# A change to a kernel

A Trainium2 kernel in raw Bass. Each change is traced through the code before it is run; then its result is given, and at the end why.

## The inputs

From the reference program:

~~~python
D_MODEL = 1024
BATCH = 1
SEQ = 256
DEPTH = 1
DEC_BATCH = 8
DEC_SEQ = 8
PAST_LEN = 2048
PAGE_SIZE = 128
N_MEM = 256
D_A = D_MODEL // 2
CONV_A = 3
D_B = D_MODEL // 2
CONV_B = 31
N_XHEADS = 4
XHEAD_DIM = D_MODEL // 8
D_X = N_XHEADS * XHEAD_DIM
N_BRANCH = 3
D_IN = 3 * D_A + 2 * D_B + D_X + N_BRANCH * D_MODEL
N_EXPERTS = 32
TOP_K = 4
D_FF = D_MODEL
SWIGLU_LIMIT = 7.0
SWIGLU_ALPHA = 1.702
MOE_BLOCK = 128
EPS = 1e-5
kernel_name = 'hybrid_gatedconv_conformer_memxattn_moe_step'
_drawn_inputs = setup_inputs
def setup_inputs(seed: int = 0) -> dict:
    key = jax.random.key(seed)
    ks = jax.random.split(key, 40)
    D = D_MODEL
    L = DEPTH
    def nrm(k, shape, scale):
        return scale * jax.random.normal(k, shape, jnp.float32)
    return {
        'x_prompt': nrm(ks[0], (BATCH, SEQ, D), 1.0),
        'x_sample': nrm(ks[1], (DEC_BATCH, DEC_SEQ, D), 1.0),
        'mem_prompt': nrm(ks[2], (BATCH, N_MEM, D), 1.0),
        'state_conv_a': nrm(ks[3], (L, DEC_BATCH, CONV_A - 1, D_A), 1.0),
        'state_conv_b': nrm(ks[4], (L, DEC_BATCH, CONV_B - 1, D_B), 0.5),
        'cache_mem_k': nrm(ks[5], (L, DEC_BATCH, N_MEM, N_XHEADS, XHEAD_DIM), 1.0),
        'cache_mem_v': nrm(ks[6], (L, DEC_BATCH, N_MEM, N_XHEADS, XHEAD_DIM), 1.0),
        'norm_mix': 1.0 + nrm(ks[7], (L, D), 0.02),
        'w_in': nrm(ks[8], (L, D, D_IN), D ** -0.5),
        'w_conv_a': nrm(ks[9], (L, CONV_A, D_A), CONV_A ** -0.5),
        'w_out_a': nrm(ks[10], (L, D_A, D), D_A ** -0.5),
        'w_conv_b': nrm(ks[11], (L, CONV_B, D_B), CONV_B ** -0.5),
        'b_conv_b': nrm(ks[12], (L, D_B), 0.02),
        'ln_conv_b_g': 1.0 + nrm(ks[13], (L, D_B), 0.02),
        'ln_conv_b_b': nrm(ks[14], (L, D_B), 0.02),
        'w_out_b': nrm(ks[15], (L, D_B, D), D_B ** -0.5),
        'norm_mem': 1.0 + nrm(ks[16], (L, D), 0.02),
        'w_mem_kv': nrm(ks[17], (L, D, 2 * D_X), D ** -0.5),
        'w_out_x': nrm(ks[18], (L, D_X, D), D_X ** -0.5),
        'w_o': nrm(ks[19], (L, D, D), D ** -0.5),
        'norm_ffn': 1.0 + nrm(ks[20], (L, D), 0.02),
        'w_router': nrm(ks[21], (L, D, N_EXPERTS), D ** -0.5),
        'b_router': nrm(ks[22], (L, N_EXPERTS), 0.01),
        'w_gu': nrm(ks[23], (L, N_EXPERTS, D, 2 * D_FF), D ** -0.5),
        'b_gu': nrm(ks[24], (L, N_EXPERTS, 2 * D_FF), 0.01),
        'w_dn': nrm(ks[25], (L, N_EXPERTS, D_FF, D), D_FF ** -0.5),
        'b_dn': nrm(ks[26], (L, N_EXPERTS, D), 0.01),
        'norm_final': 1.0 + nrm(ks[27], (D,), 0.02),
    }
def setup_inputs(seed=0):
    import zlib
    import numpy as np
    out = dict(_drawn_inputs(seed))
    spreads = {}
    factors = {'ln_conv_b_b': 2.735,
     'norm_mem': 2.854,
     'b_router': 3.011,
     'b_gu': 8.0,
     'b_dn': 8.0,
     'norm_final': 9.64,
     'ln_conv_b_g': 2.717}
    for name, (base, spread) in spreads.items():
        noise = np.random.default_rng([zlib.crc32(name.encode()), seed]).standard_normal(out[name].shape)
        drawn = base * np.exp(spread * noise) if base else spread * noise
        out[name] = __import__('jax').numpy.asarray(drawn.astype(out[name].dtype))
    for name, factor in factors.items():
        out[name] = (out[name] * factor).astype(out[name].dtype)
    return out
~~~

## The kernel

This version passes the check below. Parts that the changes do not touch are left out, as marked.

~~~python
import concourse.bass as bass
from concourse import mybir
from contextlib import ExitStack
F32 = mybir.dt.float32
I32 = mybir.dt.int32
U32 = mybir.dt.uint32
ALU = mybir.AluOpType
ACT = mybir.ActivationFunctionType
AX = mybir.AxisListType
P = 128
D = 1024
KT = D // P
SEQ = 256
NS, LS = 8, 8
T = SEQ + NS * LS
TT = 3
ROWS = [P, P, T - 2 * P]
# ... lines 18 to 22 left out
NE, TOPK = 32, 4
# ... lines 24 to 26 left out
WIN, BLK = 128, 64
WINDOWS = -(-T // WIN)
RING = 8
# ... lines 30 to 33 left out
CHUNKS = ["val", "gate", "c", "h", "k", "v", "q", "b",
# ... lines 35 to 38 left out
ZCOL = {"b": 0, "c": 512, "h": 1024, "val": 1536, "gate": 2048, "q": 2560,
        "gA0": 3072, "gA1": 3584, "gB0": 4096, "gB1": 4608, "gX0": 5120, "gX1": 5632}
CPE = 6
STREAM = [(0, c) for c in range(4)]
# ... lines 43 to 48 stand in the diff
    return n % SLOTS
def arrived(n):
    return 16 * (n // SLOTS + 1)
PLACES = [(NMIX + i) % SLOTS for i in range(4)] + [SLOTS, SLOTS + 1] + [(NMIX + i) % SLOTS for i in (4, 5)]
BONUS = AT[(0, 3)]
RINGED = [m for m in range(NCH) if m != BONUS]
# ... lines 55 to 72 stand in the diff
def program(nc, a, o, ctx):
    def sb(name, shape, dt=F32):
        return ctx.enter_context(nc.sbuf_tensor(name, shape, dt))
    def sem(name):
        return ctx.enter_context(nc.semaphore(name))
    ring = sb("ring", [P, SLOTS, 4096])
    XX = sb("XX", [P, 2 * TT, D])
    X, XN = XX[:, 0:TT, :], XX[:, TT:2 * TT, :]
    arena = sb("arena", [P, 19872])
    PS = ctx.enter_context(nc.psum_tensor("PS", [P, 8, 512], F32))
    def view(at, *dims):
        n = 1
        for d in dims:
            n *= d
        v = arena[:, at:at + n]
        names = "abcdef"[:len(dims)]
        if len(dims) > 1:
            v = v.rearrange(f"p ({' '.join(names)}) -> p {' '.join(names)}",
                            **{names[i]: dims[i] for i in range(1, len(dims))})
        return v
# ... lines 93 to 124 left out
    xT = view(8192, KT, WIN)
# ... lines 126 to 130 left out
    R = view(9480, TT, NE)
    EX = view(9576, TT, NE)
    R8 = view(9672, TT, 8)
# ... lines 134 to 140 stand in the diff
    maxf = view(9856, 2)
    maxi = view(9858, 2).bitcast(I32)
    gsel = view(9860, TT, TOPK)
    gden = view(9872, TT)
    gates = view(9876, TT, TOPK)
    GD = XN[:, 1, T:T + 2 * TT * NE].rearrange("p (t h e) -> p t h e", t=TT, h=2)
    hits = view(9984, TOPK, NE)
    rowdest = view(10112, NE)
# ... lines 149 to 158 left out
    GT = XN[:, 1, 0:T]
    bdn = XN[:, 1, 512:D]
# ... lines 161 to 164 left out
    XG = [view(15328, D), view(18400, D)]
    Zs = view(16352, 2, 512)
# ... lines 167 to 173 stand in the diff
    before = sb("before", [P, P])
    iota_e = sb("iota_e", [P, NE])
    iota_r = sb("iota_r", [P, NE])
    iota_s = sb("iota_s", [P, WIN])
# ... lines 178 to 185 left out
    ss = sb("ss", [P, 8])
    rstd = sb("rstd", [P, 8])
# ... lines 188 to 200 left out
        sem(s) for s in ("nmix_in", "mem_in", "small_in", "state_in", "x_again"))
    low_in = [sem(f"low_in{i}") for i in range(RING - SLOTS)]
    keys_in = [sem(f"keys_in{i}") for i in range(4)]
    outs, consts = sem("outs"), sem("consts")
# ... lines 205 to 214 left out
        sem(s) for s in ("mean_done", "centred", "squared", "var_done", "ln_std", "ln_scaled", "branchB"))
# ... lines 216 to 218 left out
    kts_done, kts_read = sem("kts_done"), sem("kts_read")
    y_done, gated, merged_ready, wo_done, x2_ready = (
        sem(s) for s in ("y_done", "gated", "merged_ready", "wo_done", "x2_ready"))
    ffn_sq, ffn_normed, ht_done, ht_read, logits_done = (
        sem(s) for s in ("ffn_sq", "ffn_normed", "ht_done", "ht_read", "logits_done"))
    top_ready, exp4, masks_ready, pos_done, cnt_done, cnt_ready, hot_ready = (
# ... lines 225 to 238 stand in the diff
    y_rows = nc.dram_tensor("y_rows", (TOPK * T, D), F32, kind="Internal").ap()
    y_half = y_rows.rearrange("r (h c) -> (r h) c", h=2)
# ... lines 241 to 254 left out
    def moe_ring(m, k):
        return room(moe_slot(m)).rearrange("p (k n) -> p k n", k=k)
# ... lines 257 to 262 stand in the diff
        return PS[:, 2 + half, 0:256].rearrange("p (k t) -> p k t", k=4)
    def moe_loaded(m):
# ... lines 265 to 271 stand in the diff
    @block.sync
    def _(sp):
        sp.dma_start(X[:, 0, :], x_p[:, 0, :]).then_inc(x_rows[0], 16)
        sp.dma_start(X[:, 1, :], x_p[:, 1, :]).then_inc(x_rows[1], 16)
        sp.dma_start(X[0:ROWS[2], 2, :], x_s).then_inc(x_rows[2], 16)
# ... lines 277 to 299 left out
        for i, b in enumerate("ABX"):
            used_up |= {f"g{b}0": (y_done, 8 * i + 4), f"g{b}1": (y_done, 8 * i + 8), f"o{b}": (y_done, 8 * i + 8)}
        for n in range(NMIX):
# ... lines 303 to 308 stand in the diff
                    sp.dma_start(o[name][0, 0].rearrange("(t p) h d -> p t (h d)", p=P), kvn[:, :, i, :]) \
# ... lines 310 to 321 left out
        def expert_chunk(m):
            e, c = STREAM[m]
            if c < 4:
                return sp.dma_start(moe_ring(m, 2), wgu[e, :, 2 * c:2 * c + 2, :])
            return sp.dma_start(moe_ring(m, 4), wdn[e, c - 4])
        def free(v, m):
            name, per_window, count = consumed(m)
            sp.wait_ge(main[name], per_window * v + count)
        def bonus_part(i):
            return sp.dma_start(spare[i], wgu[0, :, 6 + i, :])
        for i in range(RING):
            m = RINGED[i]
            if moe_slot(m) < SLOTS:
                sp.wait_ge(*used_up[CHUNKS[NMIX - SLOTS + (i if i < 4 else i - 2)]])
# ... lines 336 to 338 left out
            expert_chunk(m).then_inc(moe_loaded(m), 16)
# ... lines 340 to 349 stand in the diff
            sp.wait_ge(main["actT_ready"], NE * w)
            sp.wait_ge(main["dn_done"], NE * w)
# ... lines 352 to 374 stand in the diff
            sp.dma_start(y_p[:, tt, :], final[:, tt, :]).then_inc(outs, 16)
        sp.wait_ge(fin_out, 3)
        sp.dma_start(o["y_sample"].rearrange("s l d -> (s l) d"), final[0:ROWS[2], 2, :]).then_inc(outs, 16)
        sp.wait_ge(outs, 16 * 10)
    @block.gpsimd
    def _(pool):
# ... lines 381 to 384 left out
        nc.gpsimd.memset(ones[:], 1.0).then_inc(consts, 1)
        pool.wait_ge(consts, 1)
        nc.gpsimd.affine_select(out=ident[:], in_=ident[:], compare_op=ALU.not_equal, fill=1.0, base=0,
                                pattern=[[-1, P]], channel_multiplier=1).then_inc(consts, 1)
        nc.gpsimd.affine_select(out=before[:], in_=before[:], compare_op=ALU.is_gt, fill=0.0, base=0,
# ... lines 390 to 400 stand in the diff
            pool.wait_ge(z_read, j + 1)
            t = tmp[:, j % 2, :]
            nc.gpsimd.tensor_tensor(dst_p, dst_p, t[:, 0:SEQ], ALU.mult)
# ... lines 404 to 423 left out
        def scatter(v, e):
            pool.wait_ge(main["zs_ready"], NE * v + e + 1)
            for b in range(2):
                nc.gpsimd.indirect_dma_start(
                    out=y_half, out_offset=bass.IndirectOffsetOnAxis(ap=ZI[min(v, 1)][:, b, e:e + 1], axis=0),
                    in_=Zs[:, b, :], in_offset=None,
                    bounds_check=2 * TOPK * T - 1, oob_is_err=False).then_inc(main["scattered"], 16)
        def window(v):
            pool.wait_ge(main["tg_ready"], v + 1)
            if v:
# ... lines 434 to 445 stand in the diff
        window(0)
# ... lines 447 to 452 stand in the diff
                pool.nop()
            pool.nop()
        pool.nop()
    @block.scalar
    def _(act):
# ... lines 458 to 465 left out
        def link(ins):
            chain[0] += 1
            ins.then_inc(act_chain, 1)
            act.wait_ge(act_chain, chain[0])
        act.wait_ge(consts, 1)
        nc.scalar.activation(ss[:, 7:8], eps[:], ACT.Sqrt)
        for tt in range(TT):
# ... lines 473 to 477 left out
        for tt in range(TT):
# ... lines 479 to 538 left out
        for i, (dst, n) in enumerate(((outB[:, 0], 4 * PADB), (outB[:, 1], 4 * PADB), (outBp, PADB),
                                      (outA, NS * PADA), (outAp, PADA))):
# ... lines 541 to 624 left out
        def keep_rows(tt):
            rows = h_rows[tt * P:tt * P + ROWS[tt], :]
# ... lines 627 to 651 left out
        def move_tokens(v, e):
# ... lines 653 to 659 left out
            nc.scalar.activation(xT[:].rearrange("p k t -> p (k t)"), PS[:, 6:8, :].rearrange("p a b -> p (a b)"),
# ... lines 661 to 688 stand in the diff
        nc.scalar.activation(xT[:, 4:8, :].rearrange("p k t -> p (k t)"), PS[:, 1, :], ACT.Copy) \
            .then_inc(main["xT_ready"], 1)
        for tt in range(TT):
            r = ROWS[tt]
            act.wait_ge(top_ready, tt + 1)
            nc.scalar.activation(EX[0:r, tt, :], L[0:r, tt, :], ACT.Exp, bias=ss[0:r, 4 + tt:5 + tt]).then_inc(exp4, 1)
        act.wait_ge(h_out, 48)
        act.wait_ge(main["xt_turned"], 1)
        for h in range(2):
            act.dma_start(bdn[NE * h:NE * (h + 1), :], a["b_dn"][0][:, 512 * h:512 * (h + 1)]).then_inc(bdn_in, 16)
        act.wait_ge(cnt_ready, 1)
        most = act.value_load(maxi[0:1, 0:1], min_val=0, max_val=T)
        window(0)
        def over_window(w):
# ... lines 703 to 720 stand in the diff
                                 scale=1.0 / D).then_inc(ffn_sq, 1)
    @block.vector
    def _(dve):
# ... lines 724 to 728 left out
        def link(ins):
            dve.wait_ge(dve_chain, tick(ins))
# ... lines 731 to 763 left out
        for i in range(2):
            dve.wait_ge(st_in_done, 3 + i)
            nc.vector.tensor_copy(zB()[:, :, 4 * i:4 * i + 4, 0:PADB],
# ... lines 767 to 773 stand in the diff
            out_s = out[:, ct, SEQ:T].rearrange("p (s l) -> p s l", s=NS)
            for t in range(width):
                wt = CW[:, ct, w0 + t:w0 + t + 1]
                for dst, src in ((out[:, ct, 0:SEQ], ext[:, ct, t:t + SEQ]), (out_s, zs[:, :, t:t + LS])):
# ... lines 778 to 784 left out
                    else:
                        ins = nc.vector.scalar_tensor_tensor(dst, src, wt, dst, ALU.mult, ALU.add)
# ... lines 787 to 926 left out
        def order(tt):
            r = ROWS[tt]
            dve.wait_ge(pos_done, tt + 1)
            bank, col = ((2, 256), (6, 0), (4, 0))[tt]
# ... lines 931 to 933 left out
        def listing(tt):
            r = ROWS[tt]
            link(nc.vector.max(R8[0:r, tt, :], R[0:r, tt, :]))
# ... lines 937 to 946 stand in the diff
            dve.wait_ge(main["table_done"], v + 1)
            nc.vector.tensor_scalar(TG[min(v, 1)], PS[:, 7, 0:NE], float(SKIP), None, ALU.add) \
                .then_inc(main["tg_ready"], 1)
            nc.vector.tensor_copy(rowdest, PS[:, 7, NE:2 * NE]).then_inc(main["dest_ready"], 1)
        def row_list(v):
            dve.wait_ge(main["moved"], v + 1)
# ... lines 953 to 974 left out
        for tt in range(TT):
            listing(tt)
        fetch_list(0)
        for tt in range(TT):
# ... lines 979 to 986 left out
            if tt == 0:
                dve.wait_ge(h_out, 48)
                dve.wait_ge(main["xt_turned"], 1)
            for h in range(2):
# ... lines 991 to 1000 stand in the diff
                nc.vector.tensor_tensor(gbuf[:], PS[:, 0:2, :], g_bias, ALU.add).then_inc(main["g_added"], 1)
                nc.vector.tensor_tensor(ubuf[:], PS[:, 2:4, :], u_bias, ALU.add).then_inc(main["gu_read"], 1)
                dve.wait_ge(main["g_added"], n)
                nc.vector.tensor_scalar(gbuf[:], gbuf[:], LIMIT, None, ALU.min).then_inc(main["g_ready"], 1)
                dve.wait_ge(main["gu_read"], n)
# ... lines 1006 to 1014 left out
                dve.wait_ge(main["sig_done"], n)
# ... lines 1016 to 1036 stand in the diff
                list_slots(tt, slotw)
# ... lines 1038 to 1072 stand in the diff
        def tr(out, in_):
            n = in_.shape[0]
            return nc.tensor.transpose(out, in_, ident[0:n, 0:n])
        pe.wait_ge(consts, 3)
        for tt in range(TT):
# ... lines 1078 to 1157 left out
        for i, (src, n) in enumerate(zip(sources, (4 * PADB, 4 * PADB, PADB, NS * PADA, PADA))):
# ... lines 1159 to 1319 left out
        def out_proj(tt, ks):
            r = ROWS[tt]
            for k in ks:
                w = slot(chunk(f"wo{k // 4}"), 4)
                for half in range(2):
                    dst = PS[:, 2 * tt + half, :] if tt < 2 else PS[64 * half:64 * half + r, 4, :]
# ... lines 1326 to 1365 left out
        def count(tiles):
# ... lines 1367 to 1371 left out
        def table_part(v, tt):
            r = ROWS[tt]
            pe.wait_ge(main["listed"], TT * v + tt + 1)
            for j in range(TOPK):
                last = mm(PS[:, 7, 0:2 * NE], slots[0:r, tt, j, :], entries[0:r, tt, j].rearrange("p x e -> p (x e)"),
                          start=tt == 0 and j == 0, stop=tt == TT - 1 and j == TOPK - 1)
            return last
        def move_dest(v):
# ... lines 1380 to 1389 stand in the diff
        turn_rows(0)
# ... lines 1391 to 1399 left out
        for half in range(2):
# ... lines 1401 to 1415 left out
        def turn_tokens(v, e):
            pe.wait_ge(main[f"gathered{e % 2}"], 16 * ((NE // 2) * v + e // 2 + e % 2))
            rows = XG[e % 2]
# ... lines 1419 to 1423 left out
        def second_block(v, count, products):
# ... lines 1425 to 1427 left out
            with pe.If(count > BLK):
                products(1)
# ... lines 1430 to 1450 stand in the diff
                    return last
                second_block(v, count, products)
                products(0).then_inc(main["chunk_used" if c < 3 else "gu_done"], 1)
                if v == 0 and e == 0 and c == 0:
# ... lines 1455 to 1460 stand in the diff
                pe.wait_ge(main["xT_ready"], NE * v + e + 2)
            for b in range(2):
# ... lines 1463 to 1469 stand in the diff
                await_chunk(v, m)
                def products(b):
                    for j in range(4):
                        for h in range(2):
                            last = mm(PS[64 * h:64 * h + 64, 4 + b, :], actT[:, b, j, c * BLK:(c + 1) * BLK],
                                      moe_ring(m, 4)[:, j, h * 512:(h + 1) * 512], start=c == 0 and j == 0,
                                      stop=c == 1 and j == 3)
# ... lines 1477 to 1482 stand in the diff
            else:
# ... lines 1484 to 1504 stand in the diff
            for e in range(NE):
                n = NE * v + e
                count = slots_used(v, e)
                if e == 1:
# ... lines 1509 to 1533 stand in the diff
        def over_window(w):
            for tt in range(TT):
                last = table_part(w, tt)
            last.then_inc(main["table_done"], 1)
# ... lines 1538 to 1544 stand in the diff
                over_window(2)
# ... lines 1546 to 1553 stand in the diff
        "norm_final"]
# ... lines 1555 to 1557 left out
def kernel(**inputs):
# ... lines 1559 to 1564 left out
    for name in _INS:
        x = _np.ascontiguousarray(inputs[name])
        arrays[f"in_{name}"] = x
        ins[name] = nc.dram_tensor(f"in_{name}", x.shape, _mybir.dt.from_np(x.dtype), kind="ExternalInput").ap()
    for name, shape in _OUTS:
        outs[name] = nc.dram_tensor(f"out_{name}", shape, _mybir.dt.float32, kind="ExternalOutput").ap()
# ... lines 1571 to 1573 left out
~~~

## The check

Each version is built for the chip and then run in the instruction-level simulator with its race detector on. The run must end, and the outputs must be finite and agree with the reference within bounds. A version can fail by a data race, a semaphore race, a deadlock, NaN or inf, wrong values, a read of memory that it has not written, or a refusal by the build. The simulator fills memory that was never written with NaN and refuses most reads of bytes that still belong to an earlier tile. The race detector takes semaphore waits and drains, with what follows from them, as order. Queue order serves between TensorE's matmuls and transposes, except in the row-tile case below; on another engine it does not order a compute instruction's write after an earlier compute instruction's read, whatever the distance. It also counts as data races, when nothing orders them, two engines on one PSUM bank and 32-partition quadrant, reads included; two matmuls from different row tiles of one tiling mode into one bank and quadrant; and two Pool instructions in which different Q7 cores both read or both write the same 16 partitions, the cores being counted from each operand's start partition. A wait on an engine's compute instruction covers its earlier compute instructions. Most reads of SBUF or PSUM bytes last written under another tensor's name are refused, padding included.

## Change 1, to the kernel above

~~~diff
--- before.py
+++ after.py
@@ -43,6 +43,9 @@
 for _e in range(1, NE):
     STREAM += [(_e, c) for c in range(4)] + [(_e - 1, 4), (_e - 1, 5)]
 STREAM += [(NE - 1, 4), (NE - 1, 5)]
+DIRECT = range(NE - 4, NE)
+_at = STREAM.index((NE - 2, 3)) + 1
+STREAM[_at:_at] = [(NE, r) for r in range(TOPK)]
 AT = {ec: m for m, ec in enumerate(STREAM)}
 NCH = len(STREAM)
 def slot_of(n):
@@ -55,18 +58,27 @@
 TURN = {m: i for i, m in enumerate(RINGED)}
 def moe_slot(m):
     return PLACES[TURN[m] % RING]
+def is_rank(m):
+    return STREAM[m][0] == NE
+def before_it(v, i):
+    j = i - RING
+    return j - RING if v and is_rank(RINGED[j]) else j
+def stored(v, e):
+    return 32 * (e + 1) if v == 0 else 32 * (DIRECT[0] + NE * (v - 1) + e + 1)
 def consumed(m):
     e, c = STREAM[m]
+    if e == NE:
+        return "summed", 0, TT * (2 + c + 1)
     if c == 3:
         return "gu_done", NE, e + 1
     if c == 5:
         return "dn_done", NE, e + 1
-    return "chunk_used", 4 * NE, sum(x not in (3, 5) for _, x in STREAM[:m + 1])
+    return "chunk_used", 4 * NE, sum(x not in (3, 5) and y < NE for y, x in STREAM[:m + 1])
 def moe_arrived(m, v):
     s = moe_slot(m)
     mixer = -(-(NMIX - s) // SLOTS) if s < SLOTS else 0
-    turns = len(range(TURN[m] % RING, len(RINGED), RING))
-    return 16 * (mixer + turns * v + TURN[m] // RING + 1)
+    here = [i for i, x in enumerate(RINGED) if moe_slot(x) == s and not is_rank(x)]
+    return 16 * (mixer + len(here) * v + here.index(TURN[m]) + 1)
 def build(nc, a, o):
     with ExitStack() as ctx:
         program(nc, a, o, ctx)
@@ -134,7 +146,6 @@
     R8i = view(9696, TT, 8).bitcast(I32)
     lowi = view(9720, TT, 8).bitcast(I32)
     slotf = view(9744, TT, 8)
-    turn = sb("turn", [P, TT, 8], I32)
     slotw = view(9768, TT, 8)
     cntf = view(9792, NE)
     cnti = view(9824, NE).bitcast(I32)
@@ -167,7 +178,9 @@
     bias = view(17376, 2, 512)
     spread = XN[:, 2, :].rearrange("p (g n) -> p g n", g=2)
     nffnB = view(18400, D)
-    final = XN
+    hotw = [sb("hotw", [P, TT, P])[:], view(14816, TT, P)]
+    W = [sb("W", [P, 2, T])[:], XN[:, 0, 0:2 * T].rearrange("p (b t) -> p b t", b=2)]
+    final = X
     ident = sb("ident", [P, P])
     ones = sb("ones", [P, P])
     onesC = sb("onesC", [P, P])
@@ -225,14 +238,16 @@
         sem(s) for s in ("top_ready", "exp4", "masks_ready", "pos_done", "cnt_done", "cnt_ready", "hot_ready"))
     first_done, wr_ready = sem("first_done"), sem("wr_ready")
     nffn_in, bias_in, h_out = (sem(s) for s in ("nffn_in", "bias_in", "h_out"))
-    gates_ready, summed = (sem(s) for s in ("gates_ready", "summed"))
-    bdn_in, dense_ready, gt_done, gt_ready, bd_done, bd_added = (
-        sem(s) for s in ("bdn_in", "dense_ready", "gt_done", "gt_ready", "bd_done", "bd_added"))
+    bdn_in, dense_ready, gt_done, gt_ready = (
+        sem(s) for s in ("bdn_in", "dense_ready", "gt_done", "gt_ready"))
+    zeroed, hot_made, w_turned, w_copied, tile_ready = (
+        sem(s) for s in ("zeroed", "hot_made", "w_turned", "w_copied", "tile_ready"))
     yr_in = [sem(f"yr_in{i}") for i in range(TOPK)]
     fin_in, fin_out = sem("fin_in"), sem("fin_out")
     names = ("chunk_used", "spread_ready", "g_added", "u_clipped", "gathered0", "gathered1", "xt_turned", "xT_half", "xT_ready", "gu_done", "g_ready", "gu_read", "sig_done",
              "prod", "act_ready", "ta_done", "actT_ready", "dn_done", "zs_ready", "scattered",
-             "shifted", "listed", "table_done", "tg_ready", "dest_ready", "moved", "zi_ready")
+             "shifted", "listed", "table_done", "tg_ready", "dest_ready", "moved", "zi_ready",
+             "summed", "tokens_done")
     main = {s: sem(s) for s in names}
     bonus_in = sem("bonus_in")
     h_rows = nc.dram_tensor("h_rows", (T, D), F32, kind="Internal").ap()
@@ -257,6 +272,8 @@
     def samples(n):
         v = ring[:, slot_of(n), :].rearrange("p (f s m c) -> p f s m c", f=2, s=2, m=2)
         return v[:, 0], v[:, 1]
+    def in_block(v, b):
+        return v[:, b:WIN:2]
     def turn_half(tt, half):
         if tt < 2:
             return PS[:, 6 + half, :].rearrange("p (k t) -> p k t", k=4)
@@ -265,7 +282,7 @@
         s = moe_slot(m)
         return loaded[s] if s < SLOTS else low_in[s - SLOTS]
     def yr(r):
-        m = AT[(NE - 1, r)]
+        m = AT[(NE, r)]
         return moe_ring(m, 4)[:, 0:TT, :]
     normfin = moe_ring(AT[(NE - 1, 0)], 4)[:, TT, :]
     block = ctx.enter_context(nc.Block())
@@ -303,6 +320,11 @@
             mixer_chunk(n)
             if CHUNKS[n] == "gate":
                 sp.dma_start(memx[:], a["mem_prompt"][0].rearrange("(t p) d -> p t d", p=P)).then_inc(mem_in, 16)
+            if CHUNKS[n] == "gB0":
+                sp.wait_ge(consts, 4)
+                sp.dma_start(y_rows.rearrange("(p j) c -> p (j c)", p=P).rearrange("p (n c) -> p n c", c=512),
+                             W[0].rearrange("p b t -> p (b t)")[:, None, 0:512].to_broadcast([P, 20, 512])) \
+                    .then_inc(zeroed, 16)
             if CHUNKS[n] == "gA0":
                 sp.wait_ge(kv_read, 4)
                 for i, name in enumerate(("new_k", "new_v")):
@@ -340,10 +362,18 @@
         bonus_part(0).then_inc(bonus_in, 16)
         sp.wait_ge(logits_done, TT)
         bonus_part(1).then_inc(bonus_in, 16)
+        def rank_rows(r):
+            sp.dma_start(yr(r)[:, 0:2, :], y_rows[r * T:r * T + 2 * P, :].rearrange("(t p) d -> p t d", p=P)) \
+                .then_inc(yr_in[r], 16)
+            sp.dma_start(yr(r)[0:ROWS[2], 2, :], y_rows[r * T + 2 * P:(r + 1) * T, :]).then_inc(yr_in[r], 16)
         for i in range(RING, len(RINGED)):
-            free(0, RINGED[i - RING])
-            expert_chunk(RINGED[i]).then_inc(moe_loaded(RINGED[i]), 16)
-        sp.wait_ge(main["gu_done"], NE)
+            m = RINGED[i]
+            free(0, RINGED[before_it(0, i)])
+            if is_rank(m):
+                sp.wait_ge(main["scattered"], 32 * DIRECT[0])
+                rank_rows(STREAM[m][1])
+            else:
+                expert_chunk(m).then_inc(moe_loaded(m), 16)
         sp.wait_ge(cnt_ready, 1)
         most = sp.value_load(maxi[0:1, 0:1], min_val=0, max_val=T)
         def over_stream(w):
@@ -352,23 +382,23 @@
             for i in range(2):
                 bonus_part(i).then_inc(bonus_in, 16)
             for i, m in enumerate(RINGED):
+                if is_rank(m):
+                    continue
                 if i >= RING:
-                    free(w, RINGED[i - RING])
+                    free(w, RINGED[before_it(w, i)])
                 expert_chunk(m).then_inc(moe_loaded(m), 16)
-            sp.wait_ge(main["scattered"], 32 * NE * (w + 1))
+            sp.wait_ge(main["scattered"], stored(w, NE - 1))
         with sp.If(most > WIN):
             over_stream(1)
             with sp.If(most > 2 * WIN):
                 over_stream(2)
                 sp.nop()
+            for r in range(TOPK):
+                rank_rows(r)
             sp.nop()
         sp.nop()
+        sp.wait_ge(main["gu_done"], NE)
         sp.dma_start(normfin, a["norm_final"].partition_broadcast(P)).then_inc(fin_in, 16)
-        for r in range(TOPK):
-            sp.wait_ge(main["scattered"], 32 * (NE - TOPK + r + 1))
-            sp.dma_start(yr(r)[:, 0:2, :], y_rows[r * T:r * T + 2 * P, :].rearrange("(t p) d -> p t d", p=P)) \
-                .then_inc(yr_in[r], 16)
-            sp.dma_start(yr(r)[0:ROWS[2], 2, :], y_rows[r * T + 2 * P:(r + 1) * T, :]).then_inc(yr_in[r], 16)
         y_p = o["y_prompt"][0].rearrange("(t p) d -> p t d", p=P)
         for tt in range(2):
             sp.wait_ge(fin_out, tt + 1)
@@ -390,11 +420,18 @@
                                 pattern=[[1, P]], channel_multiplier=-1)
         nc.gpsimd.iota(iota_e[:], [[1, NE]], base=0, channel_multiplier=0, allow_small_or_imprecise_dtypes=True)
         nc.gpsimd.iota(iota_r[:], [[512, NE]], base=1024, channel_multiplier=0, allow_small_or_imprecise_dtypes=True)
-        nc.gpsimd.iota(iota_s[:], [[1, WIN]], base=0, channel_multiplier=0, allow_small_or_imprecise_dtypes=True)
         nc.gpsimd.iota(worth[:, :, :, 0], [[P, TT], [0, TOPK]], base=-SKIP, channel_multiplier=1,
                        allow_small_or_imprecise_dtypes=True)
         nc.gpsimd.iota(worth[:, :, :, 1], [[2 * P, TT], [-2 * T, TOPK]], base=2 * T * (TOPK - 1) - SKIP,
                        channel_multiplier=2, allow_small_or_imprecise_dtypes=True).then_inc(consts, 1)
+        for a6 in range(2):
+            for a5 in range(2):
+                for odd in range(2):
+                    columns = iota_s[:, 64 * a6 + 32 * a5:64 * a6 + 32 * a5 + 32] \
+                        .rearrange("p (c d e f b) -> p b c d e f", c=2, d=2, e=2, f=2)[:, odd]
+                    nc.gpsimd.iota(columns, [[2, 2], [1, 2], [8, 2], [32, 2]], base=4 * a6 + 16 * (a6 ^ a5) + BLK * odd,
+                                   channel_multiplier=0, allow_small_or_imprecise_dtypes=True)
+        nc.gpsimd.memset(W[0], 0.0)
         nc.gpsimd.memset(extA[:, :, 0:PADA], 0.0)
         nc.gpsimd.memset(extB[:, :, 0:PADB], 0.0).then_inc(consts, 1)
         def product(j, dst_p, dst_s, k):
@@ -434,12 +471,14 @@
                 gather(v, 0)
             gather(v, 1)
             pool.wait_ge(main["zi_ready"], v + 1)
+            last = NE if v else DIRECT[0]
             for e in range(2, NE):
                 gather(v, e)
-                if e >= 3:
+                if 3 <= e < last + 3:
                     scatter(v, e - 3)
-            for e in range(NE - 3, NE):
+            for e in range(NE - 3, last):
                 scatter(v, e)
+        pool.wait_ge(zeroed, 16)
         pool.wait_ge(small_in, 16 * 9)
         nc.gpsimd.tensor_tensor(wr[:], wr[:], nffn[:, :, None].to_broadcast([P, KT, NE]), ALU.mult).then_inc(wr_ready, 1)
         pool.wait_ge(h_out, 48)
@@ -447,6 +486,14 @@
         pool.wait_ge(cnt_ready, 1)
         most = pool.value_load(maxi[0:1, 0:1], min_val=0, max_val=T)
         with pool.If(most > WIN):
+            pool.wait_ge(main["xt_turned"], NE)
+            for r in range(TOPK):
+                pool.wait_ge(yr_in[r], 32)
+            nc.gpsimd.memset(XG[0], 0.0).then_inc(consts, 1)
+            pool.wait_ge(consts, 5)
+            nc.gpsimd.dma_start(y_rows.rearrange("(p j) c -> p (j c)", p=P).rearrange("p (n c) -> p n c", c=512),
+                                XG[0][:, None, 0:512].to_broadcast([P, 20, 512])).then_inc(zeroed, 16)
+            pool.wait_ge(zeroed, 32)
             window(1)
             with pool.If(most > 2 * WIN):
                 window(2)
@@ -661,28 +708,44 @@
                                  ACT.Copy).then_inc(main["xT_ready"], 1)
         def move_out(v, e):
             act.wait_ge(main["dn_done"], NE * v + e + 1)
-            if NE * v + e:
-                act.wait_ge(main["scattered"], 32 * (NE * v + e))
+            if v == 0 and e > DIRECT[0]:
+                act.wait_ge(main["tokens_done"], TT * (e - DIRECT[0] + 1))
+            elif v == 1 and e == 0:
+                act.wait_ge(main["tokens_done"], TT * (len(DIRECT) + 1))
+            elif NE * v + e:
+                act.wait_ge(main["scattered"], stored(v, e) - 32)
             nc.scalar.activation(Zs[:], PS[:, 4:6, :], ACT.Copy).then_inc(main["zs_ready"], 1)
+        def move_weights(t):
+            bank = 4 if t + 2 < NE else 6
+            act.wait_ge(w_turned, t - DIRECT[0] + 1)
+            nc.scalar.activation(W[t % 2], PS[:, bank:bank + 2, 0:T], ACT.Copy).then_inc(w_copied, 1)
+        def move_gates():
+            act.wait_ge(gt_done, 1)
+            nc.scalar.activation(GT[0:2 * NE, :], PS[0:2 * NE, 4, 0:T], ACT.Copy).then_inc(gt_ready, 1)
         def window(v):
             if v:
                 move_tokens(v, 0)
             for e in range(NE):
                 if e == 0:
                     move_tokens(v, 1)
+                if v == 0 and e == DIRECT[0]:
+                    move_gates()
+                if v == 0 and e - 2 in DIRECT:
+                    move_weights(e - 2)
                 act.wait_ge(main["g_ready"], NE * v + e + 1)
                 nc.scalar.activation(sbuf[:], gbuf[:], ACT.Sigmoid, scale=ALPHA).then_inc(main["sig_done"], 1)
                 if 0 < e < NE - 1:
                     move_tokens(v, e + 1)
                 elif e and v == 0:
-                    act.wait_ge(gt_done, 1)
-                    nc.scalar.activation(GT[0:2 * NE, :], PS[0:2 * NE, 7, 0:T], ACT.Copy).then_inc(gt_ready, 1)
+                    move_weights(NE - 2)
+                    move_weights(NE - 1)
                 if e >= 1:
                     move_out(v, e - 1)
                 act.wait_ge(main["ta_done"], NE * v + e + 1)
                 nc.scalar.activation(actT[:].rearrange("p b j t -> p b (j t)"), PS[:, 6:8, :], ACT.Copy) \
                     .then_inc(main["actT_ready"], 1)
-            move_out(v, NE - 1)
+            if v:
+                move_out(v, NE - 1)
         act.wait_ge(first_done, 1)
         nc.scalar.activation(xT[:, 0:4, :].rearrange("p k t -> p (k t)"), PS[:, 0, :], ACT.Copy)
         act.wait_ge(main["xt_turned"], 1)
@@ -703,18 +766,22 @@
             window(w)
             act.wait_ge(main["gathered0"], 16 * ((NE // 2) * (w + 1) - 1))
             act.wait_ge(main["gathered1"], 16 * (NE // 2) * (w + 1))
-            act.wait_ge(main["scattered"], 32 * NE * (w + 1))
+            act.wait_ge(main["scattered"], stored(w, NE - 1))
         with act.If(most > WIN):
+            move_out(0, NE - 1)
             over_window(1)
             with act.If(most > 2 * WIN):
                 over_window(2)
                 act.nop()
             act.nop()
+        with act.Else():
+            move_out(0, NE - 1)
+            act.nop()
         act.nop()
         link(nc.scalar.activation(ss[:, 7:8], eps[:], ACT.Sqrt))
         for tt in range(TT):
             r = ROWS[tt]
-            act.wait_ge(summed, (TOPK - 1) * TT + tt + 1)
+            act.wait_ge(tile_ready, tt + 1)
             link(nc.scalar.activation(gbuf[0:r].rearrange("p a b -> p (a b)"), X[0:r, tt, :], ACT.Square,
                                       accum_out=ss[0:r, tt:tt + 1]))
             nc.scalar.activation(ss[0:r, tt:tt + 1], ss[0:r, tt:tt + 1], ACT.Sqrt, bias=eps[0:r, :],
@@ -767,7 +834,7 @@
                                   PS[:, 5 + i, 0:CT * 4 * PADB].rearrange("p (c s r) -> p c s r", c=CT, s=4)) \
                 .then_inc(st_in_read, 1)
         link(nc.vector.memset(qT[:, :, T:QW], 0.0))
-        dve.wait_ge(consts, 3)
+        dve.wait_ge(consts, 4)
         dve.wait_ge(st_in_read, 4)
         def conv(width, ext, zs, out, w0, pad, ct, bias_col, done):
             prev = None
@@ -937,10 +1004,7 @@
             link(nc.vector.tensor_copy(R8i[0:r, tt, :], R8[0:r, tt, :]))
             nc.vector.tensor_tensor(picks[0:r, tt], R[0:r, tt, None, :].to_broadcast([r, TOPK, NE]),
                                     R8[0:r, tt, 0:TOPK, None].to_broadcast([r, TOPK, NE]), ALU.is_equal)
-            link(nc.vector.tensor_scalar(turn[0:r, tt, :], R8i[0:r, tt, :], 512, None, ALU.bitwise_and))
-            link(nc.vector.tensor_scalar(turn[0:r, tt, :], turn[0:r, tt, :], (WIN - 1) / 512, None, ALU.mult))
             link(nc.vector.tensor_scalar(lowi[0:r, tt, :], R8i[0:r, tt, :], 511, None, ALU.bitwise_and))
-            link(nc.vector.tensor_tensor(lowi[0:r, tt, :], lowi[0:r, tt, :], turn[0:r, tt, :], ALU.bitwise_xor))
             link(nc.vector.tensor_copy(slotf[0:r, tt, :], lowi[0:r, tt, :]))
             list_slots(tt, slotf)
         def fetch_list(v):
@@ -991,10 +1055,55 @@
                 last = nc.vector.scalar_tensor_tensor(GD[0:r, tt, h, :], EX[0:r, tt, :], gden[0:r, tt:tt + 1], M[0:r, tt, :],
                                                       ALU.mult, ALU.mult)
         last.then_inc(dense_ready, 1)
+        def one_hot(t):
+            if t - 2 in DIRECT:
+                dve.wait_ge(w_turned, t - 2 - DIRECT[0] + 1)
+            for tt in range(TT):
+                r = ROWS[tt]
+                last = nc.vector.tensor_scalar(hotw[t % 2][0:r, tt, :], iota_s[0:r, :], 1024.0 + 512.0 * t,
+                                               R[0:r, tt, t:t + 1], ALU.add, ALU.is_equal)
+            last.then_inc(hot_made, 1)
+        def token_sum(t, tt):
+            if t + 2 < NE:
+                return PS[:, 4:6, :] if tt < 2 else [PS[64 * h:64 * h + ROWS[tt], 4, :] for h in range(2)]
+            return PS[:, 2 * tt:2 * tt + 2, :] if tt < 2 else [PS[64 * h:64 * h + ROWS[tt], 6, :] for h in range(2)]
+        def add_tokens(t, signal, already):
+            for tt in range(TT):
+                r = ROWS[tt]
+                dve.wait_ge(main["tokens_done"], TT * (t - DIRECT[0] + 1) + tt + 1)
+                if already:
+                    dve.wait_ge(main["summed"], TT * (already - 1) + tt + 1)
+                if tt < 2:
+                    parts = [(X[:, tt, :].rearrange("p (a b) -> p a b", a=2), token_sum(t, tt))]
+                else:
+                    parts = [(X[0:r, tt, h * 512:(h + 1) * 512], token_sum(t, tt)[h]) for h in range(2)]
+                for x, sums in parts:
+                    if t in DIRECT:
+                        last = nc.vector.scalar_tensor_tensor(x, sums, GD[0:r, tt, 0, t:t + 1], x, ALU.mult, ALU.add)
+                    else:
+                        last = nc.vector.tensor_tensor(x, sums, x, ALU.add)
+                last.then_inc(signal, 1)
+        def add_rank(r, window, signal, already):
+            j = TOPK - 1 - r
+            dve.wait_ge(yr_in[r], 32 * window)
+            for tt in range(TT):
+                n = ROWS[tt]
+                dve.wait_ge(main["summed"], TT * (already - 1) + tt + 1)
+                nc.vector.scalar_tensor_tensor(X[0:n, tt, :], yr(r)[0:n, tt, :], gates[0:n, tt, j:j + 1], X[0:n, tt, :],
+                                               ALU.mult, ALU.add).then_inc(signal, 1)
         def window(v):
             for e in range(NE):
                 n = NE * v + e + 1
+                if v == 0 and e - 1 in DIRECT:
+                    one_hot(e - 1)
                 nc.vector.stream_shuffle(spread, bias[:], mask=[e] * 32).then_inc(main["spread_ready"], 1)
+                if v == 0 and e == DIRECT[1]:
+                    add_tokens(DIRECT[0] - 1, main["summed"], 0)
+                if v == 0 and e == DIRECT[2]:
+                    add_tokens(DIRECT[0], main["summed"], 1)
+                if v == 0 and e == DIRECT[3]:
+                    add_tokens(DIRECT[1], main["summed"], 2 + TOPK)
+                    one_hot(NE - 1)
                 dve.wait_ge(main["spread_ready"], n)
                 dve.wait_ge(main["gu_done"], n)
                 g_bias, u_bias = (spread[:, i:i + 1, :].to_broadcast([P, 2, 512]) for i in range(2))
@@ -1016,21 +1125,23 @@
                 grouped = [t[:].rearrange("p b (q j) -> p b j q", j=4) for t in (ubuf, sbuf)]
                 nc.vector.tensor_tensor(gbuf[:].rearrange("p b (j q) -> p b j q", j=4), *grouped, ALU.mult) \
                     .then_inc(main["act_ready"], 1)
+                if v == 0 and e == DIRECT[2]:
+                    for r in range(TOPK):
+                        add_rank(r, 1, main["summed"], 2 + r)
         dve.wait_ge(h_out, 48)
         dve.wait_ge(bias_in, 64)
         dve.wait_ge(cnt_ready, 1)
         most = dve.value_load(maxi[0:1, 0:1], min_val=0, max_val=T)
         window(0)
-        def add_bias(tt):
-            r = ROWS[tt]
-            dve.wait_ge(bd_done, tt + 1)
-            for h in range(2):
-                x = X[0:r, tt, h * 512:(h + 1) * 512]
-                src = PS[:, 2 * tt + h, :] if tt < 2 else PS[64 * h:64 * h + r, 6, :]
-                last = nc.vector.tensor_tensor(x, src, x, ALU.add)
-            last.then_inc(bd_added, 1)
+        def last_norm(tt):
+            r = ROWS[tt]
+            dve.wait_ge(ffn_sq, 7 + tt + 1)
+            link(nc.vector.reciprocal(rstd[0:r, tt:tt + 1], ss[0:r, tt:tt + 1]))
+            nc.vector.scalar_tensor_tensor(final[0:r, tt, :], X[0:r, tt, :], rstd[0:r, tt:tt + 1], normfin[0:r, :],
+                                           ALU.mult, ALU.mult).then_inc(fin_out, 1)
         def over_window(w):
-            dve.wait_ge(main["scattered"], 32 * NE * w)
+            if w > 1:
+                dve.wait_ge(main["scattered"], stored(w - 1, NE - 1))
             nc.vector.tensor_scalar(slotw[:], slotf[:], -float(WIN * w), None, ALU.add).then_inc(main["shifted"], 1)
             dve.wait_ge(main["shifted"], w)
             for tt in range(TT):
@@ -1038,35 +1149,23 @@
             fetch_list(w)
             row_list(w)
             window(w)
+        add_tokens(NE - 2, main["summed"], 3 + TOPK)
         with dve.If(most > WIN):
+            add_tokens(NE - 1, main["summed"], 4 + TOPK)
             over_window(1)
             with dve.If(most > 2 * WIN):
                 over_window(2)
                 dve.nop()
+            for r in range(TOPK):
+                add_rank(r, 2, main["summed"] if r < TOPK - 1 else tile_ready, 5 + TOPK + r)
+            dve.nop()
+        with dve.Else():
+            add_tokens(NE - 1, tile_ready, 4 + TOPK)
             dve.nop()
         dve.nop()
-        for r in range(TOPK):
-            j = TOPK - 1 - r
-            if r == TOPK - 1:
-                for tt in range(TT):
-                    dve.wait_ge(summed, (r - 1) * TT + tt + 1)
-                    add_bias(tt)
-            dve.wait_ge(yr_in[r], 32)
-            for tt in range(TT):
-                n = ROWS[tt]
-                if r == TOPK - 1:
-                    dve.wait_ge(bd_added, tt + 1)
-                elif r:
-                    dve.wait_ge(summed, (r - 1) * TT + tt + 1)
-                nc.vector.scalar_tensor_tensor(X[0:n, tt, :], yr(r)[0:n, tt, :], gates[0:n, tt, j:j + 1], X[0:n, tt, :],
-                                               ALU.mult, ALU.add).then_inc(summed, 1)
         dve.wait_ge(fin_in, 16)
         for tt in range(TT):
-            r = ROWS[tt]
-            dve.wait_ge(ffn_sq, 7 + tt + 1)
-            link(nc.vector.reciprocal(rstd[0:r, tt:tt + 1], ss[0:r, tt:tt + 1]))
-            nc.vector.scalar_tensor_tensor(final[0:r, tt, :], X[0:r, tt, :], rstd[0:r, tt:tt + 1], normfin[0:r, :],
-                                           ALU.mult, ALU.mult).then_inc(fin_out, 1)
+            last_norm(tt)
     @block.tensor
     def _(pe):
         mm = nc.tensor.matmul
@@ -1380,10 +1479,8 @@
             pe.wait_ge(main["dest_ready"], v + 1)
             for b in range(2):
                 for h in range(2):
-                    for odd in range(2):
-                        c, rows = 128 + NE * b, BLK * (b ^ odd)
-                        last = mm(PS[64 * h:64 * h + 64, 5, c + odd:c + NE:2], ident[:, rows:rows + BLK], rowdest[:, odd:NE:2],
-                                  start=True, stop=True)
+                    c = 128 + NE * b
+                    last = mm(PS[64 * h:64 * h + 64, 5, c:c + NE], in_block(ident, b), rowdest, start=True, stop=True)
             last.then_inc(main["moved"], 1)
         out_proj(0, range(KT)).then_inc(wo_done, 1)
         out_proj(1, range(4))
@@ -1430,21 +1527,20 @@
         def slots_used(v, e):
             if v == 0:
                 return pe.value_load(cnti[0:1, e:e + 1], min_val=0, max_val=T)
-        def gate_up(v, e, count):
+        def gate_up(v, e, count, between=None):
             for c in range(4):
                 m = AT[(e, c)]
                 await_chunk(v, m)
                 if e == 1 and c == 2:
                     pe.wait_ge(main["xT_ready"], NE * v + 2)
                 def products(b):
-                    tokens = xT[:, :, BLK * (b ^ e % 2):BLK * (b ^ e % 2) + BLK]
                     turns = [(kk, g) for kk in range(2) for g in range(2)] if c else [(kk, g) for g in range(2) for kk in range(2)]
                     for kk, g in turns:
                         k = 2 * c + kk
                         if c == 0 and kk == 0 and NE * v + e:
                             pe.wait_ge(main["gu_read" if g else "g_added"], NE * v + e)
                         for h in range(2):
-                            last = mm(PS[64 * h:64 * h + 64, 2 * g + b, :], tokens[:, k, :],
+                            last = mm(PS[64 * h:64 * h + 64, 2 * g + b, :], in_block(xT[:, k, :], b),
                                       (spare[kk] if m == BONUS else moe_ring(m, 2)[:, kk])
                                       [:, g * D + h * 512:g * D + (h + 1) * 512],
                                       start=k == 0, stop=k == KT - 1)
@@ -1455,6 +1551,8 @@
                     first_list()
                 if e == 1 and c == 1:
                     turn_act(v, 0)
+                if between:
+                    between(c)
         def turn_act(v, e):
             pe.wait_ge(main["act_ready"], NE * v + e + 1)
             if e + 1 < NE:
@@ -1463,7 +1561,7 @@
                 for j in range(4):
                     last = tr(PS[:, 6 + b, j * P:(j + 1) * P], gbuf[:, b, j * P:(j + 1) * P])
             last.then_inc(main["ta_done"], 1)
-        def down(v, e):
+        def down(v, e, between=None):
             count = slots_used(v, e)
             for c in range(2):
                 m = AT[(e, 4 + c)]
@@ -1477,6 +1575,8 @@
                     return last
                 second_block(v, count, products)
                 products(0).then_inc(main["chunk_used" if c == 0 else "dn_done"], 1)
+                if between and c == 0:
+                    between()
         def await_chunk(v, m):
             if m == BONUS:
                 pe.wait_ge(bonus_in, 32 * (v + 1))
@@ -1484,21 +1584,70 @@
                 pe.wait_ge(moe_loaded(m), moe_arrived(m, v))
         def turn_gates():
             pe.wait_ge(dense_ready, 1)
-            pe.wait_ge(main["actT_ready"], NE - 1)
+            pe.wait_ge(main["zs_ready"], DIRECT[0] - 1)
             for tt in range(TT):
                 r = ROWS[tt]
-                last = tr(PS[0:2 * NE, 7, tt * P:tt * P + r], GD[0:r, tt].rearrange("p h e -> p (h e)"))
+                last = tr(PS[0:2 * NE, 4, tt * P:tt * P + r], GD[0:r, tt].rearrange("p h e -> p (h e)"))
             last.then_inc(gt_done, 1)
+        def token_sum(t, tt, h):
+            if t + 2 < NE:
+                return PS[:, 4 + h, :] if tt < 2 else PS[64 * h:64 * h + ROWS[tt], 4, :]
+            return PS[:, 2 * tt + h, :] if tt < 2 else PS[64 * h:64 * h + ROWS[tt], 6, :]
+        def sums_read(triples, tt):
+            pe.wait_ge(main["summed"], TT * (triples - 1) + tt + 1)
         def bias_sum(tt):
             r = ROWS[tt]
             if tt == 0:
                 pe.wait_ge(gt_ready, 1)
                 pe.wait_ge(bdn_in, 32)
-            for half in range(2):
-                dst = PS[:, 2 * tt + half, :] if tt < 2 else PS[64 * half:64 * half + r, 6, :]
-                rows = slice(NE * half, NE * (half + 1))
-                last = mm(dst, GT[rows, tt * P:tt * P + r], bdn[rows, :], start=True, stop=True)
-            last.then_inc(bd_done, 1)
+                pe.wait_ge(main["zs_ready"], DIRECT[0])
+            else:
+                sums_read(1, tt - 1)
+            for h in range(2):
+                rows = slice(NE * h, NE * (h + 1))
+                last = mm(token_sum(0, tt, h), GT[rows, tt * P:tt * P + r], bdn[rows, :], start=True, stop=True)
+            last.then_inc(main["tokens_done"], 1)
+        def turn_hot(t):
+            pe.wait_ge(hot_made, t - DIRECT[0] + 1)
+            if t + 2 < NE:
+                pe.wait_ge(main["zs_ready"], t + 1)
+            elif t + 1 < NE:
+                pe.wait_ge(main["actT_ready"], NE - 1)
+            else:
+                pe.wait_ge(w_copied, t - DIRECT[0])
+            bank = 4 if t + 2 < NE else 6
+            for b in range(2):
+                for tt in range(TT):
+                    r = ROWS[tt]
+                    for h in range(2):
+                        last = mm(PS[64 * h:64 * h + 64, bank + b, tt * P:tt * P + r], in_block(hotw[t % 2][0:r, tt, :], b),
+                                  ident[0:r, 0:r], start=True, stop=True)
+            last.then_inc(w_turned, 1)
+        def to_tokens(t, tt):
+            r = ROWS[tt]
+            count = slots_used(0, t)
+            both = lambda b: [mm(token_sum(t, tt, h), W[t % 2][64 * h:64 * h + 64, b, tt * P:tt * P + r],
+                                 Zs[64 * h:64 * h + 64, b, :], start=b == 0, stop=True) for h in range(2)][-1]
+            both(0)
+            with pe.If(count > BLK):
+                both(1)
+            pe.nop().then_inc(main["tokens_done"], 1)
+        def amid(e):
+            t = e - 2
+            def pieces(c):
+                if e == DIRECT[0] and c == 0:
+                    turn_gates()
+                if e == DIRECT[1] and c:
+                    bias_sum(c - 1)
+                if t in DIRECT and c == 0:
+                    turn_hot(t)
+                if t in DIRECT and c:
+                    if c == 1:
+                        pe.wait_ge(w_copied, t - DIRECT[0] + 1)
+                    else:
+                        sums_read(t - DIRECT[0] + 2 + (TOPK if t > DIRECT[0] else 0), c - 2)
+                    to_tokens(t, c - 1)
+            return pieces if e >= DIRECT[0] else None
         def window(v):
             if v:
                 turn_tokens(v, 0)
@@ -1509,25 +1658,45 @@
                     pe.wait_ge(main["xT_half"], v + 1)
                 else:
                     pe.wait_ge(main["xT_ready"], n + 1)
-                gate_up(v, e, count)
+                gate_up(v, e, count, None if v else amid(e))
                 if n == 0:
                     move_dest(0)
                 if e + 1 < NE:
                     turn_tokens(v, e + 1)
                 elif v == 0:
-                    turn_gates()
+                    turn_hot(NE - 2)
+                    turn_hot(NE - 1)
                 if e:
                     pe.wait_ge(main["actT_ready"], n)
                     if n > 1:
                         pe.wait_ge(main["zs_ready"], n - 1)
+                    if v == 0 and e == DIRECT[0]:
+                        pe.wait_ge(gt_ready, 1)
+                    if v == 0 and e >= DIRECT[1]:
+                        sums_read(e - DIRECT[0] + (TOPK if e > DIRECT[2] else 0), TT - 1)
                     down(v, e - 1)
                 if v == 0 and e == NE - 1:
-                    pe.wait_ge(gt_ready, 1)
+                    pe.wait_ge(w_copied, len(DIRECT))
                 if e:
                     turn_act(v, e)
+            if v == 0:
+                last_experts()
+                return
             pe.wait_ge(main["actT_ready"], NE * (v + 1))
             pe.wait_ge(main["zs_ready"], NE * (v + 1) - 1)
             down(v, NE - 1)
+        def last_experts():
+            t = NE - 2
+            pe.wait_ge(main["gu_read"], NE)
+            pe.wait_ge(main["zs_ready"], NE - 1)
+            to_tokens(t, 0)
+            to_tokens(t, 1)
+            pe.wait_ge(main["actT_ready"], NE)
+            down(0, NE - 1, lambda: to_tokens(t, 2))
+            pe.wait_ge(main["zs_ready"], NE)
+            for tt in range(TT):
+                sums_read(4 + TOPK, tt)
+                to_tokens(NE - 1, tt)
         pe.wait_ge(cnt_ready, 1)
         most = pe.value_load(maxi[0:1, 0:1], min_val=0, max_val=T)
         window(0)
@@ -1538,7 +1707,7 @@
             move_dest(w)
             window(w)
         with pe.If(most > WIN):
-            pe.wait_ge(main["zs_ready"], NE)
+            pe.wait_ge(main["summed"], TT * (5 + TOPK))
             over_window(1)
             with pe.If(most > 2 * WIN):
                 pe.wait_ge(main["zs_ready"], 2 * NE)
@@ -1546,8 +1715,6 @@
                 pe.nop()
             pe.nop()
         pe.nop()
-        for tt in range(TT):
-            bias_sum(tt)
 _INS = ["x_prompt", "x_sample", "mem_prompt", "state_conv_a", "state_conv_b", "cache_mem_k", "cache_mem_v",
         "norm_mix", "w_in", "w_conv_a", "w_out_a", "w_conv_b", "b_conv_b", "ln_conv_b_g", "ln_conv_b_b", "w_out_b",
         "norm_mem", "w_mem_kv", "w_out_x", "w_o", "norm_ffn", "w_router", "b_router", "w_gu", "b_gu", "w_dn", "b_dn",
~~~

### Trace

1. Hunks in order.
- STREAM: four rank entries `(NE, r)` are inserted after `(NE-2,3)`. `DIRECT` = 28..31. `before_it`, `stored`, `consumed` and `moe_arrived` handle them.
- SBUF: `turn` goes; `hotw`, `W` come; `final = X`.
- Semaphores: `zeroed`, `hot_made`, `w_turned`, `w_copied`, `tile_ready`, `summed`, `tokens_done`.
- SP: `y_rows` is zeroed at gB0; ranks load inside the ring.
- Pool: new `iota_s` order, `W[0]` memset, 28 scatters in window 0, zeroing again on overflow.
- ACT: `move_weights`, `move_gates`, new `move_out` waits.
- DVE: `one_hot`, `add_tokens`, `add_rank`.
- PE: `in_block`, `turn_hot`, `to_tokens`, bias in banks 4 and 5, `last_experts`.

2. Ring positions. Expert e >= 1 starts at m = 4+6(e-1), so (29,0) is 172 and (30,3) is 181. Ranks take m = 182..185, (29,4),(29,5) are 186, 187, (31,0..3) are 188..191, and (30,4) to (31,5) are 192..195. With BONUS = 3 removed, each ring predecessor is m-8. Rank 0 follows (29,2), rank 1 (29,3), ranks 2 and 3 (28,4),(28,5). Then (31,2),(31,3),(30,4),(30,5) follow the ranks and wait `summed` 9, 12, 15, 18. `moe_arrived` omits ranks, which increment `yr_in`, so the loaded counts agree.

3. Can SP block PE? Ranks wait `scattered` 32*28 = 896. Pool's loop has `3 <= e < 31`, giving scatters 0..27, and `range(29, 28)` is empty. Scatter 27 needs `zs_ready` 28, from ACT's e=28 trip. After the ranks come (29,4) and (29,5), needed by `down(29)` in trip 30 and freed by (30,0) and (30,1) of that trip's `gate_up`. Chunk (31,2) needs rank 0 added by DVE at the end of trip 30, which needs nothing of trip 31. There is no cycle.

4. Slot order. `in_block` takes columns b, b+2, and so on. In `iota_s` the value is 2c + d + 8e + 32f + 4*a6 + 16*(a6^a5) + 64*odd. The bits 1, 2, 4, 8, 16, 32 each appear once and (a6, a6^a5) is a bijection, so even columns hold 0..63 and odd ones 64..127. Block 1 therefore matters only for count > 64. `move_dest` takes row 2i+b of `rowdest` into row i, matching xT column 2i+b. The four-dim pattern fits the 4-D layout.

5. One-hot values. `iota_r` is 1024+512e, and listing masks with 511 and compares slots with `iota_s`. `one_hot` adds 1024+512t and compares with R, so it needs R = that plus the slot; `order` is partly left out, but the mask of 511 agrees. All integers stay below 2^24. `turn_hot` gives W[i, token] = hot[token, 2i+b], K = r, N = r, on both halves. Legal.

6. Are unfilled slots finite? Their W entries are zero, so finite Zs gives zero. XG rows skipped by bounds keep older arena contents. Where those were first written is left out; nothing printed makes them NaN.

7. `y_rows`. 1280*1024/128 = 10240 = 20*512, so the zero DMA covers it; `consts` 4 covers the W memset. Pool waits `zeroed` 16 ahead of all scatters. Tokens whose rank belongs to a direct expert read zero, and `GD[.., 0, t]` supplies that gate in `add_tokens`. Nothing is counted twice.

8. Trips 28 and 29. `turn_gates` waits `zs_ready` 27 and writes bank 4; `down(27)` waits `gt_ready`. `bias_sum(0)` waits `zs_ready` 28; tiles 1 and 2 wait `summed` 1 and 2. DVE's `add_tokens(27)` precedes its `gu_done` wait, so it can feed them. `down(28)` waits `summed` 3.

9. Trip 30. `turn_hot(28)` waits `hot_made` 1 and `zs_ready` 29; ACT copies, `w_copied` 1. `to_tokens(28, 0..2)` raise `tokens_done` 4..6, with `summed` 4 and 5 between. `down(29)` waits 6. Then four ranks bring `summed` to 18. ACT's `move_out(29)` waits `tokens_done` 6 before replacing Zs.

10. Trip 31. `sums_read` is called with 29-28+2+4 = 7, so waits are 19 and 20, and `add_tokens(29)` starts from 18. It signals 21, which `down(30)` awaits. `turn_hot(30)` uses banks 6 and 7 after `actT_ready` 31; `turn_hot(31)` waits `hot_made` 4 and `w_copied` 3. ACT supplies the latter after its sigmoid, which needs `gu_done` 32 and, through DVE's `add_tokens(29)`, `tokens_done` 9, both already given. `turn_act(31)` waits `w_copied` 4.

11. Last experts. Banks 0..3 are free by `gu_read` 32, bank 6 by `actT_ready` 32. `move_out(31)` waits `tokens_done` 12, raised inside `down(31)`, and `zs_ready` 32 follows. `sums_read(8, tt)` waits 22..24, which `add_tokens(30)` supplies. `tile_ready` comes once per tile.

12. Row tiles. `to_tokens` halves use K=64 row tiles 0 and 64. For tt < 2 they write separate banks, and for tt = 2 separate quadrant pairs. Tile 2's upper half enters bank 4, which row tile 0 wrote for tile 1; `sums_read(…, c - 2)` orders that. At the end, bank 6 gets the same row tile for each half both times.

13. The increment `pe.nop().then_inc(main["tokens_done"], 1)`. The Trainium skill's PSUM page says a nop's increment can fire while a matmul is in flight; an increment belongs on the matmul or a drain. DVE would then read the bank early on silicon. Does the check see it? Its stated rule names compute instructions; taken here as saying that a wait on an engine's compute instruction covers its earlier compute instructions, it has no printed exception for nops. Read literally, the wait covers both matmuls in the simulator. This stays the real doubt: excluding sequencer instructions would make it a certain race at `to_tokens(28, 0)`.

14. Reuse of W and hotw. `move_weights(30)` writes `W[0]` after `w_turned` 3, later on PE than `to_tokens(28)`. `one_hot(30)` waits `w_turned` 1 and `one_hot(31)` waits 2. `W[1]` ends at column 640 of XN row 0; GD ends at 512, where bdn begins. `hotw[1]` ends at 15200, below XG[0] at 15328; its lower neighbours are left out.

15. Tail. `normfin` loads over (31,0) after `gu_done` 32 and column block TT is outside yr's rows. `final = X` is written after `ffn_sq` of that tile. Named tensors grow by 1536+2560-96 = 4000 bytes; the whole total cannot be formed.

16. Weighing. Counts, bank handovers and ring order all agree. The riskiest access is DVE's read of the token sums, which only the nop's increment orders; the check's rule on waits closes it, with hardware safety doubtful. The forecast is a pass, with a data race as the main alternative.

Verdict before the run: it passes the check (chance of passing: 60 in 100).

### Result

The version failed with a data race.

~~~text
PsumBankConflict: PSUM bank conflict (core 0): DVE READ(PS) and the earlier PE WRITE(PS) both use PSUM bank 4, partitions 0-31, and nothing orders them: the earlier instruction is PE instruction #3192 and engine DVE is only synchronized with PE instructions through #3183.
Prior Instruction I-12857 :  PE Matmult out=[dt.float32@PS_set+2048:[[4096, 128], [1, 512]]] in=[dt.float32@arena_set+16352:[[19872, 64], [1, 512]], dt.float32@W_set:[[640, 64], [1, 128]]] start_tensor_calc=True stop_tensor_calc=True tile_size=(64, 128) tile_position=(0, 0) 
Current Instruction I-5274 : DVE TensorScalarPtr wait:S[summed]>=1 out=[dt.float32@XX_set:[[6144, 128], [1, 1024]]] in=[dt.float32@PS_set+2048:[[4096, 128], [1, 1024]], dt.float32@XX_set+4444:[[6144, 128], [1, 1]], dt.float32@XX_set:[[6144, 128], [1, 1024]]] op0=AluOpType.mult reverse0=False op1=AluOpType.add reverse1=False apply_transpose=False is_tensor_scalar_addr=False is_scalar_tensor_tensor=True is_tensor_tensor_scan=False negate_second_output=False  update:S[summed]++1
~~~

## Trying a fix

Step 13 found this fault. PE #3192 is the block-0, lower-half matmul of `to_tokens(28, 0)` into bank 4; the DVE read is `add_tokens(28)`, column 4444 being its gate. The nop's `tokens_done` leaves DVE ordered only through #3183, so a last matmul must signal on either path.

~~~diff
--- before.py
+++ after.py
@@ -1629,8 +1629,12 @@
             both = lambda b: [mm(token_sum(t, tt, h), W[t % 2][64 * h:64 * h + 64, b, tt * P:tt * P + r],
                                  Zs[64 * h:64 * h + 64, b, :], start=b == 0, stop=True) for h in range(2)][-1]
-            both(0)
             with pe.If(count > BLK):
-                both(1)
-            pe.nop().then_inc(main["tokens_done"], 1)
+                both(0)
+                both(1).then_inc(main["tokens_done"], 1)
+                pe.nop()
+            with pe.Else():
+                both(0).then_inc(main["tokens_done"], 1)
+                pe.nop()
+            pe.nop()
         def amid(e):
             t = e - 2
~~~

Each call still raises `tokens_done` once, now from its last matmul, which covers the other half and block 0. DVE's bank reads and ACT's overwrites of `Zs` are then ordered, for all four direct experts. Block order and start flags stay. `Else` on PE follows the form used on ACT and DVE. The remaining risk is a later fault in the last experts that this one hid, or wrong values; memory use does not change. Chance of passing: 77 in 100.

The patched version passed the check.

The pass confirms that a matmul's increment orders DVE's bank reads on the branch that ran; the patched version was not run on a chip. The patch cures the fault rather than quieting the check: still one increment per call, with the products and their flags unchanged. No part of the change is given up, and no other printed `nop` carries an increment. The pass shows nothing of how often a chip would strike the race.

## Why change 1 failed

The rule is in the PSUM page of the Trainium skill: a sequencer instruction waits only for earlier instructions to be dispatched, while an update attached to an engine instruction fires at completion. Before the change, `bias_sum` signalled with `last.then_inc(bd_done, 1)` on a matmul. A chip is exposed to a stale read and, with PE and DVE in one bank and quadrant, to `PSUM_COLLISION`.

The trace in hindsight. Step 13 quoted the right line and the right rule, then closed it with "Read literally, the wait covers both matmuls in the simulator", assuming that "a wait on an engine's compute instruction" includes a sequencer nop. The other bank handovers printed for PE signal from a matmul or transpose (`last.then_inc`, `products(0).then_inc`), so the code showed before the run that this one was unlike the rest.

Step 16 then said that the bank handovers agree and that the check's rule on waits closes this one; both are false for `to_tokens`. Steps 9 and 11 treated `tokens_done` 6 and 12 as proof of finished products, which they were not.

Step 12 says that `sums_read(…, c - 2)` orders tile 2's upper half in bank 4 after tile 1. That chain also passes through DVE's wait on the nop's increment, so it did not hold in the failing version; it does in the patched version.

Step 15's conclusion on `normfin` holds, and more simply than it says: (31,0) has turn 187, ring place 3, while the ranks take places 5, 6, 7 and 0, so `normfin` shares no chunk with `yr`.

To carry over. An increment on a `nop`, after a conditional or anywhere else, is no completion signal for the matmuls before it, unless their engine has already waited for them or drained. The increment that lets another engine touch the bank or the operands belongs on the last matmul of every path, or on a drain after them.
